# A change to a kernel

A Trainium2 kernel in raw Bass. Each change is traced through the code before it is run; then its result is given, and at the end why.

## The inputs

From the reference program:

~~~python
D_MODEL = 1024
BATCH = 1
SEQ = 512
DEPTH = 2
EPS = 1e-6
NEG_INF = -1e30
FORCED_SCORE = 1e9
NSA_HEADS = 8
NSA_KV_GROUPS = 2
NSA_HEAD_DIM = 64
CMP_BLOCK = 32
CMP_STRIDE = 16
CMP_HIDDEN = 256
SEL_BLOCK = 64
SEL_TOP_N = 16
WINDOW = 512
NSA_Q_BLOCK = 64
MLA_HEADS = 8
MLA_Q_RANK = 256
MLA_KV_RANK = 128
MLA_NOPE_DIM = 64
MLA_ROPE_DIM = 32
MLA_V_DIM = 64
ROPE_THETA = 10000.0
ATTN_Q_BLOCK = 128
REL_BUCKETS = 32
REL_MAX_DIST = 128
CONV_WIDTH = 3
D_FF = 2816
N_EXPERTS = 8
TOP_K = 2
D_FF_EXPERT = 1408
MOE_ROW_BLOCK = 256
NSA_Q_W = NSA_HEADS * NSA_HEAD_DIM
NSA_KV_W = NSA_KV_GROUPS * NSA_HEAD_DIM
NSA_GATE_W = NSA_HEADS * 3
EVEN_IN_SIZES = (NSA_Q_W,) + (NSA_KV_W,) * 6 + (NSA_GATE_W, MLA_Q_RANK, MLA_KV_RANK, MLA_ROPE_DIM)
EVEN_IN_W = sum(EVEN_IN_SIZES)
MIX_OUT_W = NSA_HEADS * NSA_HEAD_DIM + MLA_HEADS * MLA_V_DIM
DEPTH_2 = 1
CHUNK = 64
D_MIX = D_MODEL
LRU_WIDTH = D_MIX // 4
LRU_HEADS = 4
LRU_HEAD_DIM = LRU_WIDTH // LRU_HEADS
CONV_WIDTH_2 = 4
def setup_inputs(seed=0):
    out = dict(first_inputs(seed))
    for name, value in second_inputs(seed + 1).items():
        if name != "x":
            out[name + "_2"] = value
    return out
def setup_inputs(seed=0):
    import zlib
    import numpy as np
    out = dict(_drawn_inputs(seed))
    spreads = {}
    factors = {'nsa_q_norm': 6.854,
     'nsa_k_norm': 3.498,
     'mla_cq_norm': 3.376,
     'mla_ckv_norm': 3.224,
     'mla_q_norm': 4.216,
     'mla_k_norm': 4.639,
     'moe_b_router': 2.858,
     'norm1_g_2': 3.114,
     'lru_ba_2': 64.0,
     'lru_bx_2': 22.343,
     'lru_norm_g_2': 15.873,
     'fox_qnorm_g_2': 7.646,
     'fox_knorm_g_2': 7.891,
     'fox_norm_g_2': 14.781,
     'rwkv_w2_2': 8.0,
     'rwkv_a0_2': 5.802,
     'rwkv_kk_2': 145.45,
     'rwkv_ka_2': 6.065,
     'rwkv_ln_g_2': 33.444,
     'rwkv_ln_b_2': 35.089,
     'norm2_g_2': 3.843,
     'router_gb_2': 36.051,
     'router_eb_2': 37.465,
     'conv_b_2': 2.739}
    for name, (base, spread) in spreads.items():
        noise = np.random.default_rng([zlib.crc32(name.encode()), seed]).standard_normal(out[name].shape)
        drawn = base * np.exp(spread * noise) if base else spread * noise
        out[name] = jnp.asarray(drawn.astype(out[name].dtype))
    for name, factor in factors.items():
        out[name] = (out[name] * factor).astype(out[name].dtype)
    return out
~~~

## The kernel

This version passes the check below. Parts that the changes do not touch are left out, as marked.

~~~python
import math
from contextlib import ExitStack, contextmanager
import numpy as np
import concourse.bass as bass
from concourse import mybir
F32 = mybir.dt.float32
F32R = mybir.dt.float32r
ALU = mybir.AluOpType
ACT = mybir.ActivationFunctionType
AX = mybir.AxisListType
P = 128
SEQ, DM = 512, 1024
NT = SEQ // P
KD = DM // P
# ... lines 15 to 17 left out
def stage(nc, name, sems):
    handles = {s: nc.alloc_semaphore(f"{name}_{s}") for s in sems.split()}
    with nc.Block(name=name, no_gpsimd_drain=True) as block:
        yield block, handles
    nc.clear_and_free_semaphores(list(handles.values()))
    nc.all_engine_barrier(sem_only=True)
# ... lines 24 to 35 left out
def stay_busy(nc, C, n, bank=7):
    for _ in range(n):
        nc.tensor.matmul(C.PS[:, bank, 0:P], C.ident[:, :], C.ones[:, :], start=True, stop=True)
def norm_transpose(nc, C, x, gain, xnT, xs, name, loads=None, gain_loaded=None, clear=None, ahead=None):
    with ExitStack() as mem, stage(nc, name, "squared_a squared_v mean root rstd scaled turned placed") as (block, s):
        ss = mem.enter_context(nc.sbuf_tensor(name + "_ss", [P, 4, NT], F32))
        PS = C.PS
# ... lines 43 to 47 left out
        def _(act):
            for t in (0, 1):
                nc.scalar.activation(xs[:, t], x[:, t], ACT.Square, accum_out=ss[:, 0, t:t + 1]).then_inc(s["squared_a"], 1)
            act.wait_ge(s["mean"], 1)
            nc.scalar.activation(ss[:, 2], ss[:, 1], ACT.Sqrt).then_inc(s["root"], 1)
            act.wait_ge(s["rstd"], 1)
            for t in range(NT):
                nc.scalar.activation(xs[:, t], x[:, t], ACT.Copy, scale=ss[:, 3, t:t + 1]).then_inc(s["scaled"], 1)
# ... lines 56 to 58 left out
        def _(dve):
            for t in (2, 3):
                nc.vector.tensor_tensor_reduce(out=xs[:, t], in0=x[:, t], in1=x[:, t], scale=1.0, scalar=0.0, op0=ALU.mult,
                                               op1=ALU.add, accum_out=ss[:, 0, t:t + 1]).then_inc(s["squared_v"], 1)
            dve.wait_ge(s["squared_a"], 2)
            dve.wait_ge(s["squared_v"], 2)
            nc.vector.tensor_scalar(ss[:, 1], ss[:, 0], 1.0 / DM, EPS, ALU.mult, ALU.add).then_inc(s["mean"], 1)
            dve.wait_ge(s["root"], 1)
            nc.vector.reciprocal(ss[:, 3], ss[:, 2]).then_inc(s["rstd"], 1)
# ... lines 68 to 71 left out
            for t in range(NT):
                dve.wait_ge(s["turned"], t + 1)
# ... lines 74 to 78 left out
        def _(pe):
            keep_awake(nc, C)
            for t in range(NT):
                pe.wait_ge(s["scaled"], t + 1)
                for k in range(KD):
                    ins = nc.tensor.transpose(PS[:, 2 * t + k // 4, (k % 4) * P:(k % 4 + 1) * P],
                                              xs[:, t].rearrange("p (m k) -> p k m", k=KD)[:, k], C.ident[:, :])
                ins.then_inc(s["turned"], 1)
# ... lines 87 to 94 stand in the diff
            loads(sp)
            for t in range(NT):
                sp.wait_ge(s["scaled"], t + 1)
                sp.dma_start(rows_kept[t * P:(t + 1) * P], xs[:, t]).then_inc(kept, 16)
        @block.gpsimd
        def _(pool):
            constants(Steps(pool, s["made"]))
        def half(t, h):
            return xnT[:, 4 * h:4 * h + 4, t * P:(t + 1) * P], PS[:, 2 * (t % 3) + h].rearrange("p (k c) -> p k c", k=4)
        @block.scalar
        def _(act):
            for t in (0, 1):
                nc.scalar.activation(xnT[:, 2 * t:2 * t + 2].rearrange("p a b -> p (a b)"), x[:, t], ACT.Square,
                                     accum_out=ss[:, 0, t:t + 1]).then_inc(s["squared_a"], 1)
            act.wait_ge(s["mean"], 1)
            nc.scalar.activation(ss[:, 2], ss[:, 1], ACT.Sqrt).then_inc(s["root"], 1)
            for t in range(NT):
                act.wait_ge(s["turned"], t + 1)
                for h in ((0, 1) if t < 2 else (0,)):
                    ins = nc.scalar.activation(*half(t, h), ACT.Copy)
                ins.then_inc(s["placed_a"], 1)
        @block.vector
        def _(dve):
            for t in (2, 3):
                nc.vector.tensor_tensor_reduce(out=xnT[:, 2 * t:2 * t + 2].rearrange("p a b -> p (a b)"), in0=x[:, t], in1=x[:, t],
                                               scale=1.0, scalar=0.0, op0=ALU.mult, op1=ALU.add,
                                               accum_out=ss[:, 0, t:t + 1]).then_inc(s["squared_v"], 1)
            dve.wait_ge(s["squared_a"], 2)
            dve.wait_ge(s["squared_v"], 2)
            nc.vector.tensor_scalar(ss[:, 1], ss[:, 0], 1.0 / DM, EPS, ALU.mult, ALU.add).then_inc(s["mean"], 1)
            dve.wait_ge(s["root"], 1)
            nc.vector.reciprocal(ss[:, 3], ss[:, 2]).then_inc(s["rstd"], 1)
            dve.wait_ge(s["rstd"], 1)
            dve.wait_ge(*loaded)
            for t in range(NT):
                nc.vector.scalar_tensor_tensor(out=xs[:, t], in0=x[:, t], scalar=ss[:, 3, t:t + 1], in1=gain,
                                               op0=ALU.mult, op1=ALU.mult).then_inc(s["scaled"], 1)
# ... lines 132 to 139 stand in the diff
            def turn(t):
                pe.wait_ge(s["scaled"], t + 1)
                if t >= 3:
                    pe.wait_ge(s["placed_a"], t - 2)
                for k in range(KD):
                    ins = nc.tensor.transpose(PS[:, 2 * (t % 3) + k // 4, (k % 4) * P:(k % 4 + 1) * P],
                                              xs[:, t].rearrange("p (m k) -> p k m", k=KD)[:, k], C.ident[:, :])
                ins.then_inc(s["turned"], 1)
            def logits(t):
                pe.wait_ge(s["placed_a"], t + 1)
# ... lines 150 to 164 stand in the diff
        if loads is not None:
            @block.sync
            def _(sp):
                loads(sp)
        @block.tensor
        def _(pe):
            for n, (pairs, rows, cols, take) in enumerate(jobs):
                if ready is not None:
# ... lines 173 to 189 left out
def norm_features(nc, C, name, groups, eps=EPS):
# ... lines 191 to 193 left out
    with ExitStack() as mem, stage(nc, name, "squared summed logged rstd steps normed") as (block, s):
# ... lines 195 to 198 left out
        PS = C.PS
# ... lines 200 to 217 left out
        def _(act):
            act.wait_ge(s["squared"], 1)
            for batch in batches:
# ... lines 221 to 227 left out
                for g in batch:
                    rows, n = part(groups[g]["src"][0])
                    act.wait_ge(s["logged"], g + 1)
                    nc.scalar.activation(rs[rows, g % (2 * B), 0:n], rs[rows, g % (2 * B), 0:n], ACT.Exp,
                                         scale=-0.5).then_inc(s["rstd"], 1)
# ... lines 233 to 244 left out
        def _(dve):
            step = Steps(dve, s["steps"])
            def newton(gs, k):
                for g in gs:
                    rows, n = part(groups[g]["src"][0])
                    y, t, N = rs[rows, g % (2 * B), 0:n], tt[rows, g % 2, 0:n], groups[g]["n"]
                    if k == 0:
                        dve.wait_ge(s["rstd"], g + 1)
# ... lines 253 to 270 left out
def attention(nc, C, name, jobs, loads=None, beside=None):
# ... lines 272 to 275 left out
    with ExitStack() as mem, stage(
            nc, name, "scored biased maxed exped inv coef scaled turned placed valued stored " + (beside.sems if beside else "")) as (block, s):
# ... lines 278 to 281 left out
        PS = C.PS
# ... lines 283 to 294 left out
        def _(pe):
# ... lines 296 to 315 left out
            def values(m, kb):
                both = jobs[2 * m], jobs[2 * m + 1]
                bank, start, stop = 5 + both[0]["bank"], both[0]["start"], both[0]["stop"]
# ... lines 319 to 324 left out
                            nc.tensor.matmul(PS[job["rows"], bank, :], job["first"][0], job["first"][1], start=True, stop=False)
                for n, job in enumerate(both):
                    ins = nc.tensor.matmul(PS[job["rows"], bank, kb * P:SEQ], job["v"](kb), pT[:, (2 * m + n) % 4, kb, kb * P:SEQ],
                                           start=kb == 0 and start and job["first"] is None, stop=kb == NT - 1 and stop)
# ... lines 329 to 345 left out
        def _(act):
            def exps(u):
# ... lines 348 to 383 left out
        def _(dve):
# ... lines 385 to 397 left out
            def coef(u):
                job, i = jobs[u // NT], u % NT
                dve.wait_ge(s["exped"], u + 1)
                at = slice(u % 8, u % 8 + 1)
# ... lines 402 to 448 left out
    return nc.alloc_sbuf_tensor_at(name, shape, F32R, offset=nc.sbuf_base - size)
def f32(ap):
    return ap.bitcast(F32)
# ... lines 452 to 458 left out
        PS = C.PS
# ... lines 460 to 493 left out
def split_features(nc, C, name, xnT, xL, xH, jobs, plain=(), chained=False, loads=None, wH=None):
# ... lines 495 to 499 left out
        PS = C.PS
# ... lines 501 to 570 left out
def gated_parts(nc, C, name, xnT, x, parts, F, wg, wu, wd):
    NF = F // P
    ND = 2 * NF
    UR, DR = 4, NF
# ... lines 575 to 579 left out
    with ExitStack() as mem:
        def sb(n, shape, dt=F32R):
            return mem.enter_context(nc.sbuf_tensor(name + n, shape, dt))
# ... lines 583 to 590 left out
        PS = C.PS
# ... lines 592 to 603 left out
        block, s = mem.enter_context(stage(nc, name, sems))
        @block.sync
        def _(sp):
# ... lines 607 to 609 left out
            for e in range(parts):
                for c in range(NF):
                    before = c - UR + NF if c >= UR else last_user[c % UR]
                    if e or c >= UR:
                        sp.wait_ge(s["up_free"], e * NF + before + 1)
# ... lines 615 to 733 left out
class RouteTiles:
    def __init__(self, nc, mem, name, NC, NE, NW, OVER, V):
        def sb(n, shape, dt=F32):
            return mem.enter_context(nc.sbuf_tensor(name + n, shape, dt))
        self.nc, self.NE, self.CAP, self.OVER, self.NC, self.V = nc, NE, P + OVER, OVER, NC, V
        self.table, self.dests, self.ids = sb("_table", [P, 18], I32), sb("_dests", [P, NC, NT], U32), sb("_ids", [P, NT], U32)
        self.idx, self.xt = sb("_idx", [P, 1], U32), sb("_xt", [P, DM])
        self.idxo, self.xto = (sb("_idxo", [OVER, 1], U32), sb("_xto", [OVER, DM])) if OVER else (None, None)
        self.cw = sb("_cw", [P, NW]) if NW else None
        self.rel, self.last_slot = sb("_rel", [P, NC, NT]), sb("_last_slot", [P, P])
        self.x_come = nc.alloc_semaphore(name + "_x_come")
# ... lines 745 to 763 stand in the diff
        return make
def plan_passes(nc, C, name, tiles, hits, token_rows, kept, pick, weigh, exps, busy, weights=None, token_weights=None, ring=None):
    Q, NC, NE, CAP, OVER, V = 16, len(hits), tiles.NE, tiles.CAP, tiles.OVER, tiles.V
    table, dests = tiles.table, tiles.dests
    def sb(n, shape, m):
        return m.enter_context(nc.sbuf_tensor(name + n, shape, F32))
# ... lines 770 to 776 stand in the diff
        PS = C.PS
        flat = mask[:, :, :].rearrange("p t e -> p (t e)")
        @block.sync
        def _(sp):
            if ring is not None:
                sp.wait_ge(s["chosen"], 1)
                ring.first(sp, sp.value_load(table[0:1, Q + 1:Q + 2], min_val=0, max_val=NE - 1))
            if weights is not None:
                sp.wait_ge(s["weighed"], 1)
                sp.dma_start(token_weights.rearrange("(t p) e -> p t e", p=P), weights).then_inc(s["weights_kept"], 16)
                sp.wait_ge(s["weights_kept"], 16)
        @block.gpsimd
        def _(pool):
            pool.wait_ge(kept, 16 * NT)
            pool.wait_ge(s["indexed"], 1)
            nc.gpsimd.indirect_dma_start(out=tiles.xt[:, :], out_offset=None, in_=token_rows,
                                         in_offset=bass.IndirectOffsetOnAxis(ap=tiles.idx[:, 0:1], axis=0)).then_inc(tiles.x_come, 16)
            if OVER:
                nc.gpsimd.indirect_dma_start(out=tiles.xto[:, :], out_offset=None, in_=token_rows,
                                             in_offset=bass.IndirectOffsetOnAxis(ap=tiles.idxo[:, 0:1], axis=0)).then_inc(tiles.x_come, 16)
        @block.tensor
        def _(pe):
            stay_busy(nc, C, busy[0])
            pe.wait_ge(s["masked"], 1)
            nc.tensor.matmul(PS[:, 0, 0:NT * NE], C.ones[:, :], flat, start=True, stop=True).then_inc(s["counted"], 1)
            nc.tensor.matmul(PS[:, 1, 0:NT * NE], tiles.before[:, :], flat, start=True, stop=False)
            for j in range(1, NT):
                ins = nc.tensor.matmul(PS[:, 1, j * NE:NT * NE], C.ones[:, :], flat[:, 0:(NT - j) * NE], start=False, stop=j == NT - 1)
            ins.then_inc(s["placed"], 1)
            stay_busy(nc, C, busy[1])
# ... lines 807 to 820 stand in the diff
            exps(act, s)
        @block.vector
        def _(dve):
            step = Steps(dve, s["steps"])
            pick(step)
            if NC == 2:
                nc.vector.tensor_tensor(mask[:, :, :], hits[0][:, :, :], hits[1][:, :, :], ALU.add).then_inc(s["masked"], 1)
            else:
                nc.vector.tensor_copy(mask[:, :, :], hits[0][:, :, :]).then_inc(s["masked"], 1)
# ... lines 830 to 833 left out
            if OVER:
# ... lines 835 to 841 left out
                nc.vector.tensor_copy(table[:, Q + 1:Q + 2], lead[:, :]).then_inc(s["chosen"], 1)
                nc.vector.tensor_scalar(first, rank, float(CAP), None, ALU.mult)
                step(nc.vector.tensor_scalar(wide, rank, float(V), float(OVER), ALU.is_lt, ALU.mult))
# ... lines 845 to 852 left out
                step(nc.vector.scalar_tensor_tensor(out=t[:, 3], in0=t[:, 3], scalar=float(CAP), in1=wide, op0=ALU.mult, op1=ALU.subtract))
# ... lines 854 to 862 left out
                step(nc.vector.scalar_tensor_tensor(out=place[:, :, :], in0=past[:, 3], scalar=float(OVER), in1=past[:, 4], op0=ALU.mult, op1=ALU.add))
            else:
# ... lines 865 to 869 left out
                step(nc.vector.tensor_scalar(t[:, 3], t[:, 3], float(CAP), None, ALU.mult))
# ... lines 871 to 873 left out
            for c in range(NC):
                ins = nc.vector.tensor_tensor(own[:, c], place[:, :, :], hits[c][:, :, :], ALU.mult)
            step(ins)
            step(nc.vector.tensor_reduce(at[:, :, :], own[:, :, :, :], AX.X, ALU.add))
            shape = [P, NC * NT, CAP]
            nc.vector.tensor_tensor(hot[:, :, :], bcast(at[:, :, :].rearrange("p c t -> p (c t)").unsqueeze(2), shape),
                                    bcast(tiles.slot[:, :].unsqueeze(1), shape), ALU.is_equal).then_inc(s["hot"], 1)
            nc.vector.tensor_copy(dests[:, :, :], at[:, :, :])
            fixed = NE - 1.0 if OVER else -1.0
            nc.vector.tensor_scalar(t[:, 0, 0:1], t[:, 1, NE - 1:NE], -float(CAP), -float(CAP) * fixed, ALU.mult, ALU.add).then_inc(s["last"], 1)
            full = [P, Q, NE]
            if OVER:
                nc.vector.tensor_tensor(eq[:, :, :], bcast(rank.unsqueeze(1), full), bcast(tiles.qi[:, :].unsqueeze(2), full), ALU.is_equal)
                step(nc.vector.tensor_tensor(le[:, :, :], bcast(cum8.unsqueeze(1), full), bcast(tiles.qi[:, :].unsqueeze(2), full), ALU.is_le))
                step(nc.vector.tensor_tensor(eq[:, :, :], eq[:, :, :], bcast(index.unsqueeze(1), full), ALU.mult))
                step(nc.vector.tensor_tensor(le[:, :, :], le[:, :, :], eq[:, :, :], ALU.add))
            else:
                step(nc.vector.tensor_tensor(le[:, :, :], bcast(t[:, 1].unsqueeze(1), full), bcast(tiles.qi[:, :].unsqueeze(2), full), ALU.is_le))
            step(nc.vector.tensor_reduce(tf[:, :], le[:, :, :], AX.X, ALU.add))
            step(nc.vector.tensor_scalar(tf[:, :], tf[:, :], NE - 1.0, None, ALU.min))
            dve.wait_ge(s["last"], 1)
            nc.vector.tensor_scalar(tiles.rel[:, :, :], at[:, :, :], t[:, 0, 0:1], None, ALU.add)
# ... lines 896 to 904 stand in the diff
                dve.wait_ge(s["spread"], 1)
                nc.vector.tensor_copy(tiles.cw[:, :], PS[:, 4, 0:weights.shape[2]])
    return Q
def top_pair(nc, step, scores, tiles, t, one, two, rest, shape):
    first_max(nc, step, scores, tiles.index[:, :, :], tiles.low[:, :, :], t[:, 0], t[:, 1], one[:, :, :], shape)
    step(nc.vector.scalar_tensor_tensor(out=rest[:, :, :], in0=one[:, :, :], scalar=NEG, in1=scores, op0=ALU.mult, op1=ALU.add))
    first_max(nc, step, rest[:, :, :], tiles.index[:, :, :], tiles.low[:, :, :], t[:, 2], t[:, 1], two[:, :, :], shape)
class ExpertWeights:
# ... lines 913 to 925 left out
    def down(self, tile, i, ring):
        return tile[:, i % ring, 0:self.size(i)].rearrange("p (r f) -> p r f", f=DM)
    def columns(self, tile, i, ring, kk):
        flat = tile[:, i % ring, 0:self.size(i)]
# ... lines 930 to 951 left out
def sorted_passes(nc, C, name, x, xnT, ring, tiles, Q, NE, F, NW, OVER, V, least, weights, store_tile=None):
# ... lines 953 to 955 left out
    CAP = P + OVER
    G = P // OVER if OVER else 1
    made_rows = C.made_rows[name]
    token_rows = C.token_rows[name]
# ... lines 960 to 962 left out
    NC = len(chunks)
    part = F // NW if NW else F
    pieces = [[(max(f, j * part), min(f + n, (j + 1) * part), j) for j in range(max(NW, 1)) if max(f, j * part) < min(f + n, (j + 1) * part)]
              for f, n in chunks]
    NI, S = len(items), 3 if OVER else 4
    after = lambda offset, last=NI - 1: {min(4 * c + offset, last): c for c in range(NC)}
# ... lines 969 to 976 left out
    def before(over):
# ... lines 978 to 981 left out
    with ExitStack() as mem, stage(nc, name, sems) as (block, s):
        def sb(n, shape, dt=F32R):
            return mem.enter_context(nc.sbuf_tensor(name + n, shape, dt))
        wH, wL = sb("_wH", [P, S, HK * 512]), sb("_wL", [P, S, HK * 512])
        hTH, hTL, xgH, xgL = sb("_hTH", [P, NF, P]), sb("_hTL", [P, NF, P]), sb("_xgH", [P, KD, P]), sb("_xgL", [P, KD, P])
        xt, idx, xto, idxo, cw = tiles.xt, tiles.idx, tiles.xto, tiles.idxo, tiles.cw
# ... lines 988 to 1001 left out
        PS, used = C.PS, s["used"]
# ... lines 1003 to 1013 left out
        def _(pool):
            def gather_next(q, over):
                pool.dma_start(idx[:, :], slots[q + 1, 0:P]).then_inc(s["idx_come"], 16)
                if over:
                    pool.dma_start(idxo[:, :], slots[q + 1, P:CAP]).then_inc(s["idx_come"], 16)
                pool.wait_ge(s["idx_come"], before(over)(q, 16 * NA, 16) + 16 * (NA if over else 1))
                pool.sem_inc(s["issued"], 1)
                nc.gpsimd.indirect_dma_start(out=xt[:, :], out_offset=None, in_=token_rows,
                                             in_offset=bass.IndirectOffsetOnAxis(ap=idx[:, 0:1], axis=0)).then_inc(x_come, 16)
                if NW:
                    nc.gpsimd.indirect_dma_start(out=cwt[:, :], out_offset=None, in_=C.token_weights,
                                                 in_offset=bass.IndirectOffsetOnAxis(ap=idx[:, 0:1], axis=0)).then_inc(s["cw_come"], 16)
                if over:
                    nc.gpsimd.indirect_dma_start(out=xto[:, :], out_offset=None, in_=token_rows,
                                                 in_offset=bass.IndirectOffsetOnAxis(ap=idxo[:, 0:1], axis=0)).then_inc(x_come, 16)
            def store(q, over):
                pool.wait_ge(s["o_act"], before(over)(q, NA, 1) + (NA if over else 1) + NA)
                pool.sem_inc(s["issued"], 1)
                pool.dma_start(go[q, 0:P], O[:, :]).then_inc(s["stored"], 16)
                for j in range(G if over else 0):
                    pool.dma_start(go[q, P:CAP, j * DM // G:(j + 1) * DM // G], Oo[j * OVER:(j + 1) * OVER, :]).then_inc(s["stored"], 16)
                pool.wait_ge(s["stored"], before(over)(q, 16 * NO, 16) + 16 * (NO if over else 1))
# ... lines 1036 to 1405 left out
def make_consts(nc, mem):
    C = Consts()
    C.PS = mem.enter_context(nc.psum_tensor("PS", [P, 8, 512], F32))
    C.ident = mem.enter_context(nc.sbuf_tensor("ident", [P, P], F32))
    C.ones = mem.enter_context(nc.sbuf_tensor("ones", [P, P], F32))
    C.ones64 = mem.enter_context(nc.sbuf_tensor("ones64", [P, P], F32))
    C.causal = mem.enter_context(nc.sbuf_tensor("causal", [P, P], F32))
    C.one = mem.enter_context(nc.sbuf_tensor("one", [P, 1], F32))
    C.root_of_one = mem.enter_context(nc.sbuf_tensor("root_of_one", [P, 1], F32))
    C.gains = mem.enter_context(nc.sbuf_tensor("gains", [P, 3, KD], F32))
    C.gains_come = nc.alloc_semaphore("gains_come")
# ... lines 1417 to 1421 left out
NH, HD = 8, 64
CMP_L, CMP_S = 32, 16
NCMP = (SEQ - CMP_L) // CMP_S + 1
MQK, ROT = 96, 32
# ... lines 1426 to 1451 left out
def head_of_row():
    pick = np.zeros((P, 6, NH), np.float32)
# ... lines 1454 to 1467 left out
def mixer_even(nc, C, D, x, xnT):
    with ExitStack() as mem:
        def sb(name, shape, m=mem):
            return m.enter_context(nc.sbuf_tensor("ev_" + name, shape, F32))
# ... lines 1472 to 1484 left out
        T = sb("T", [P, NH, 2 * P])
        ring = low_alias(nc, "ev_ring", [P, 2, KD, P])
# ... lines 1487 to 1491 left out
        pieces = [(Q0, KC0), (KC0, KS0), (KS0, KW0), (KW0, CQ0), (CQ0, EV_W)]
        with ExitStack() as memB:
# ... lines 1494 to 1500 left out
            with ExitStack() as memW:
# ... lines 1502 to 1535 left out
                with ExitStack() as m0, stage(nc, "start", "zeroed ident squared_a squared_v mean root rstd scaled turned made copied") as (block, s):
# ... lines 1537 to 1555 left out
                    def _(pool):
                        step = Steps(pool, s["zeroed"])
                        step(nc.gpsimd.memset(C.ident[:, :], 0.0))
                        nc.gpsimd.affine_select(out=C.ident[:, :], in_=C.ident[:, :], compare_op=ALU.not_equal, fill=1.0,
                                                base=0, pattern=[[-1, P]], channel_multiplier=1).then_inc(s["ident"], 1)
# ... lines 1561 to 1565 left out
                        step(nc.gpsimd.affine_select(out=C.causal[:, :], in_=C.causal[:, :], compare_op=ALU.is_ge, fill=NEG,
                                                     base=0, pattern=[[-1, P]], channel_multiplier=1))
# ... lines 1568 to 1587 left out
                        nc.vector.tensor_scalar(ss[:, 1], ss[:, 0], 1.0 / DM, EPS, ALU.mult, ALU.add).then_inc(s["mean"], 1)
# ... lines 1589 to 1607 left out
                            nc.tensor.matmul(PS[0:NH, 5 + i, :], relb[:, :], E[:, i * SEQ:(i + 1) * SEQ], start=True, stop=True)                                 .then_inc(s["made"], 1)
# ... lines 1609 to 1655 left out
        pick, spread = sb("pick", [P, 6, NH]), sb("spread", [NH, 6, P])
# ... lines 1657 to 1659 left out
        def fill(sp):
# ... lines 1661 to 1666 left out
            for k in range(2):
# ... lines 1668 to 1670 left out
                for e in range(2):
                    rope, turned = (uq[:, k, a + e * P:a + (e + 1) * P].rearrange("p (j d) -> p j d", d=ROT) for a in (SEQ, SEQ + 2 * P))
# ... lines 1673 to 1711 left out
def norms_and_hidden(nc, C, groups, kc, vc, X, pos, pair, w1, hid, hid4, gate, gq, gm, flip, flip32, loaded, small, load_table):
# ... lines 1713 to 1715 left out
    with ExitStack() as mem, stage(nc, "ev_hidden", "ready spread X_taken squared summed logged rstd steps normed hid_made gelu sigmoid copied made") as (block, s):
# ... lines 1717 to 1720 left out
        PS = C.PS
# ... lines 1722 to 1729 left out
        def _(pool):
# ... lines 1731 to 1738 left out
            step = Steps(pool, s["made"])
            for tile in (flip, flip32):
                step(nc.gpsimd.memset(tile, 0.0))
            step(nc.gpsimd.affine_select(out=flip, in_=flip, compare_op=ALU.not_equal, fill=1.0,
                                         base=-(P - 1), pattern=[[1, P]], channel_multiplier=1))
            step(nc.gpsimd.affine_select(out=flip32, in_=flip32, compare_op=ALU.not_equal, fill=1.0,
                                         base=-31, pattern=[[-32, 4], [1, 32]], channel_multiplier=1))
            pool.wait_ge(s["sigmoid"], 1)
            g0 = gate[:, 0].rearrange("p (h b) -> p h b", b=3)[:, :, 0]
            nc.gpsimd.affine_select(out=g0, in_=g0, compare_op=ALU.is_ge, fill=0.0, base=-(CMP_L - 1),
                                    pattern=[[0, NH]], channel_multiplier=1)
# ... lines 1750 to 1843 left out
def compressed_scores(nc, C, q, qz, kc_gain, kcT, hid, hid4, w2, vblk, T, Tr, TcT, flip, flip32, gate, pcT, none, loaded):
    with ExitStack() as mem, stage(nc, "ev_compressed", "keys keys_taken squared summed logged rstd steps normed turned_table values table_taken values_taken "
                                   "scored kept_a kept_v by_token lowered exped summed_up weighed turned zeroed queries") as (block, s):
        def sb(name, shape):
            return mem.enter_context(nc.sbuf_tensor("ev_cs_" + name, shape, F32))
        st, sc = sb("st", [P, 2, SEQ]), sb("sc", [P, 2, NT, 4, 32])
        sq, rs, tt, ec, m = sb("sq", [P, 64]), sb("rs", [P, 64]), sb("tt", [P, 64]), sb("ec", [P, 1]), sb("m", [P, 3, 32])
        PS = C.PS
        rows = sc[:, :, :, :, :].rearrange("p g t h c -> p (g t h) c")
# ... lines 1853 to 1952 left out
def latent_heads(nc, C, cq, ckv, kr, uq, ukv, gm, cosT, sinT, turn, pick, spread, qm, km, vm, loaded, filled):
    N = MQK
    with ExitStack() as mem, stage(nc, "ev_latent_heads", "zeroed made squared q_copied k_copied q_cos k_cos k_sin k_turned q_sin "
                                   "q_turned logged exped steps q_rstd k_rstd q_roped k_roped q_done k_done v_taken moved") as (block, s):
        def sb(name, shape):
            return mem.enter_context(nc.sbuf_tensor("lh_" + name, shape, F32))
# ... lines 1959 to 1962 left out
        PS = C.PS
# ... lines 1964 to 1980 left out
        def _(pe):
            made = [0]
            def bank():
# ... lines 1984 to 1996 left out
                nc.tensor.matmul(bank(), ukv[:, m * P:(m + 1) * P], ckv, start=True, stop=True).then_inc(s["made"], 1)
            def k_rope(i):
                nc.tensor.matmul(bank(), turn[HD:MQK, i], kr[HD:MQK, :], start=True, stop=True).then_inc(s["made"], 1)
            def value(t):
                nc.tensor.matmul(bank(), ckv[:, t * P:(t + 1) * P], ukv[:, SEQ:2 * SEQ], start=True, stop=True).then_inc(s["made"], 1)
            def spread_out(i, w):
                nc.tensor.matmul(bank(), spread[:, w], rs[:, i], start=True, stop=True).then_inc(s["made"], 1)
# ... lines 2004 to 2033 left out
            nc.tensor.matmul(sums, C.ones[0:ROT, 0:NH], sq[0:ROT, 10], start=False, stop=True).then_inc(s["made"], 1)
# ... lines 2035 to 2140 left out
def mixer_odd(nc, C, D, x, xnT):
    TAPS = 3
    with ExitStack() as mem:
        def sb(name, shape, m=mem):
            return m.enter_context(nc.sbuf_tensor("od_" + name, shape, F32))
# ... lines 2146 to 2201 left out
def first_max(nc, step, scores, index, low, top, at, hit, shape):
    step(nc.vector.tensor_reduce(top, scores, AX.X, ALU.max))
    step(nc.vector.tensor_tensor(hit, scores, bcast(top.unsqueeze(2), shape), ALU.is_equal))
    step(nc.vector.scalar_tensor_tensor(out=hit, in0=hit, scalar=-16.0, in1=index, op0=ALU.mult, op1=ALU.add))
    step(nc.vector.tensor_reduce(at, hit, AX.X, ALU.min))
    step(nc.vector.tensor_tensor(hit, low, bcast(at.unsqueeze(2), shape), ALU.is_equal))
def moe_top2(nc, C, D, x, xnT):
    NE, F = D["moe_w_gate"].shape[1], D["moe_w_gate"].shape[3]
# ... lines 2210 to 2212 left out
    with ExitStack() as mem:
        def sb(name, shape, m=mem):
            return m.enter_context(nc.sbuf_tensor("moe_" + name, shape, F32))
        loaded, kept = nc.alloc_semaphore("moe_loaded"), nc.alloc_semaphore("moe_kept")
        ring = ExpertWeights(nc, mem, "moe_pass", F, cut(gv), cut(uv), lambda e: dv[e], 0)
        tiles = RouteTiles(nc, mem, "moe_plan", 2, NE, 0, 32, 5)
        one, two, pair = sb("one", [P, NT, NE]), sb("two", [P, NT, NE]), sb("pair", [P, 5, NT])
        with ExitStack() as front:
            wr, br, score = sb("wr", [P, KD, NE], front), sb("br", [P, NE], front), sb("score", [P, NT, NE], front)
# ... lines 2222 to 2228 left out
            constants = tiles.constants(front, "moe_plan", NE)
            def pick(step):
                top_pair(nc, step, score[:, :, :], tiles, pair, one, two, rest, shape)
            def weigh(dve, step, s):
                nc.vector.tensor_tensor(pair[:, 3], pair[:, 2], pair[:, 0], ALU.subtract).then_inc(s["paired"], 1)
                dve.wait_ge(s["exped"], 1)
                step(nc.vector.tensor_scalar(pair[:, 1], pair[:, 4], 1.0, None, ALU.add))
                step(nc.vector.reciprocal(pair[:, 0], pair[:, 1]))
                step(nc.vector.tensor_tensor(pair[:, 2], pair[:, 4], pair[:, 0], ALU.mult))
            def exps(act, s):
# ... lines 2239 to 2245 stand in the diff
        nc.all_engine_barrier(sem_only=True)
def ffn(nc, C, D, x, xnT):
    parts = 2
    F = D["ffn_w_gate"].shape[2] // parts
    gv, uv = (D[n][0].rearrange("(p k) (e f) -> e p k f", k=KD, f=F) for n in ("ffn_w_gate", "ffn_w_up"))
    dv = D["ffn_w_down"][0].rearrange("(e c p) d -> e p c d", e=parts, p=P)
    gated_parts(nc, C, "ffn", xnT, x, parts, F, lambda e: gv[e], lambda e: uv[e], lambda e: dv[e])
def moe_groups(nc, C, D, x, xnT, store_tile):
    NE, F = D["exp_w_gate_2"].shape[1], D["exp_w_gate_2"].shape[3]
    NG = D["router_gw_2"].shape[2]
    PG = NE // NG
    gv, uv = (D[n][0].rearrange("(g h e) (p k) f -> g h p k e f", g=NG, h=2, k=KD) for n in ("exp_w_gate_2", "exp_w_up_2"))
    dv = D["exp_w_down_2"][0].rearrange("(g e) (c p) d -> g p (e c) d", g=NG, p=P)
    with ExitStack() as mem:
        def sb(name, shape, m=mem):
            return m.enter_context(nc.sbuf_tensor("hm_" + name, shape, F32))
        loaded, kept = nc.alloc_semaphore("hm_loaded"), nc.alloc_semaphore("hm_kept")
        ring = ExpertWeights(nc, mem, "hm_pass", PG * F, lambda e, c: gv[e, c], lambda e, c: uv[e, c], lambda e: dv[e], PG)
        tiles = RouteTiles(nc, mem, "hm_plan", 1, NG, PG, 0, 0)
        with ExitStack() as front:
            wr, br, score = sb("wr", [P, KD, NG + NE], front), sb("br", [P, NG + NE], front), sb("score", [P, NT, NG + NE], front)
            xs, gx = sb("xs", [P, NT, DM], front), sb("gx", [P, DM], front)
            def loads(sp):
# ... lines 2269 to 2272 left out
                ring.first(sp, 0)
# ... lines 2274 to 2276 left out
            one, two, rest = (sb(n, [P, NT, PG], front) for n in ("one", "two", "rest"))
            pair = sb("pair", [P, 5, NT], front)
            shape, inner = [P, NT, NG], [P, NT, PG]
            def pick(step):
                first_max(nc, step, score[:, :, 0:NG], tiles.index[:, :, :], tiles.low[:, :, :], t[:, 0], t[:, 1], group[:, :, :], shape)
            def weigh(dve, step, s):
                nc.vector.tensor_tensor(ex[:, :, :], score[:, :, 0:NG], bcast(t[:, 0].unsqueeze(2), shape), ALU.subtract).then_inc(s["paired"], 1)
# ... lines 2284 to 2300 left out
                nc.vector.tensor_tensor(w[:, :, :], one[:, :, :], bcast(t[:, 3].unsqueeze(2), inner), ALU.mult).then_inc(s["weighed"], 1)
            def exps(act, s):
# ... lines 2303 to 2307 left out
            Q = plan_passes(nc, C, "hm_plan", tiles, [group], C.token_rows["hm_pass"], kept, pick, weigh, exps, (5, 4, 20), w[:, :, :], C.token_weights)
        sorted_passes(nc, C, "hm_pass", x, xnT, ring, tiles, Q, NG, PG * F, PG, 0, 0, NG, None, store_tile)
        nc.clear_and_free_semaphores([loaded, kept, tiles.x_come, *ring.loaded])
# ... lines 2311 to 2322 left out
def second_inputs(nc, C, D, xnT, xH, win, W, WL, wfl, loaded, pieces, small, smalls, cols, taps, wa, wx, xa, ga, fq, fq_even, fk, fk_even, fv, fl, pm, yT, decay):
    xL, PS = C.xL, C.PS
    RH, NF, NV = 3, 4, NT + 1
# ... lines 2326 to 2333 left out
    sems = ("made taken x_high x_split high split steps act lam soft conv gated sigm la curve gap root lru squared summed logged rstd newton normed "
            "shifted mixed bent copied decayed placed begun")
    with ExitStack() as mem, stage(nc, "s_in", sems) as (block, s):
        def sb(n, shape, dt=F32):
            return mem.enter_context(nc.sbuf_tensor("s_in_" + n, shape, dt))
# ... lines 2339 to 2347 left out
        def weights(j):
# ... lines 2349 to 2617 left out
def mixer_second(nc, C, D, x, xnT):
    with ExitStack() as mem:
        def sb(name, shape, m=mem):
            return m.enter_context(nc.sbuf_tensor("s_" + name, shape, F32))
# ... lines 2622 to 2632 left out
        pieces = [(FV0, FL0), (XA0, FQ0), (FQ0, FK0), (FK0, FV0), (PC0, PC0 + 512), (PC0 + 512, IN_W)]
# ... lines 2634 to 2642 left out
        tiles = lambda n: D[n][0].rearrange("(i p) -> p i", p=P)
# ... lines 2644 to 2676 left out
        At, Bt, Kt, Rt, al, gl, bonus, rs, eLx, enL, eL = (
            memF.enter_context(nc.sbuf_tensor("rw_" + n, [P, 2, SEQ], F32)) for n in
# ... lines 2679 to 2701 left out
        self.nc, self.C, self.pm, self.p, self.cols, self.low = nc, C, pm, pm[:, :, 1:], cols, low
# ... lines 2703 to 2736 left out
        t, PS, p, low, C = self.nc.tensor, self.C.PS, self.p, self.low, self.C
# ... lines 2738 to 2771 left out
        a, PS, flat, cols = self.nc.scalar, self.C.PS, self.flat, self.cols
# ... lines 2773 to 2795 left out
        v, PS, flat, cols, p = self.nc.vector, self.C.PS, self.flat, self.cols, self.p
# ... lines 2797 to 2851 left out
        step(v.scalar_tensor_tensor(out=t, in0=t, scalar=-0.5 / FW, in1=y, op0=ALU.mult, op1=ALU.mult))
        step(v.scalar_tensor_tensor(out=y, in0=t, scalar=1.5, in1=y, op0=ALU.add, op1=ALU.mult))
# ... lines 2854 to 2856 left out
def rwkv(nc, C, D, yT, xnT, pm, cols, prep, spare, At, Bt, Kt, Rt, al, gl, bonus, eLx, enL, eL, masks, loads):
    PR, HH = 2, 4
    with ExitStack() as mem:
        def sb(name, shape, m=mem):
            return m.enter_context(nc.sbuf_tensor("rw_" + name, shape, F32))
        p = pm[:, :, 1:]
        with ExitStack() as m:
# ... lines 2864 to 2874 left out
            S = sb("S", [P, 9, PR, HD], m)
# ... lines 2876 to 2888 left out
            def kept(T, t):
# ... lines 2890 to 2905 left out
            def turned(by, need, parts, take):
                return job(by, need, [(n // 2, slice(n % 2 * P, (n % 2 + 1) * P), full, part, C.ident[:, :], "turn", True)
                                      for n, part in enumerate(parts)], take)
            def by_token(t, qi):
                c = slice(t * P, (t + 1) * P)
                def take(ps):
                    v = ps[:, 0, 0:256].rearrange("p (b a d) -> p a b d", b=2, a=2)
                    if qi == 0:
                        nc.scalar.activation(rows4(AT, t), v, ACT.Copy)
                        return nc.scalar.activation(rows4(AN, t)[:, :, :, 0:HD], v, ACT.Copy)
                    return nc.scalar.activation(tok[:, t, qi - 1].rearrange("p (a b) d -> p a b d", a=2), v, ACT.Copy)
                return turned("A", (), [p[:, 4 + pr, c] if qi == 3 else (At, Bt, Kt)[qi][:, pr, c] for pr in range(PR)], take)
# ... lines 2918 to 2988 left out
            slot = [made_g[t] % 4 * 2 for t in tiles]
# ... lines 2990 to 3153 left out
        xnT = mem.enter_context(nc.sbuf_tensor("xnT", [P, KD, SEQ], F32))
        xL = low_alias(nc, "xnT_low", [P, KD, SEQ])
        C = make_consts(nc, mem)
        C.xL = xL
        def dram(name, shape, dt=F32):
            return nc.dram_tensor(name, shape, dt, kind="Internal").ap()
        most = {"moe_pass": 15 * 160 + 32, "hm_pass": 8 * P}
        C.slots = {n: dram(n + "_slots", [a, 1], U32) for n, a in most.items()}
        C.made_rows = {n: dram(n + "_made", [a, DM]) for n, a in most.items()}
        C.token_rows = {n: dram(n + "_tokens", [SEQ, DM]) for n in most}
        C.token_weights = dram("hm_pass_token_weights", [SEQ, 4])
# ... lines 3165 to 3188 left out
~~~

## The check

Each version is built for the chip and then run in the instruction-level simulator with its race detector on. The run must end, and the outputs must be finite and agree with the reference within bounds. A version can fail by a data race, a semaphore race, a deadlock, NaN or inf, wrong values, a read of memory that it has not written, or a refusal by the build. The simulator fills memory that was never written with NaN and refuses most reads of bytes that still belong to an earlier tile.

## Change 1, to the kernel above

~~~diff
--- before.py
+++ after.py
@@ -87,8 +87,9 @@
             pe.wait_ge(s["placed"], 1)
             stay_busy(nc, C, 12, 0)
 def norm_route(nc, C, name, x, xs, xnT, gain, w, bias, score, n, loads, loaded, rows_kept, kept, constants):
-    with ExitStack() as mem, stage(nc, name, "squared_a squared_v mean root rstd scaled turned placed_a placed_v logit made") as (block, s):
+    with ExitStack() as mem, stage(nc, name, "squared_a squared_v mean root rstd scaled turned placed_a placed_v logit kept by_token made") as (block, s):
         ss = mem.enter_context(nc.sbuf_tensor(name + "_ss", [P, 4, NT], F32))
+        lg = mem.enter_context(nc.sbuf_tensor(name + "_lg", [n, SEQ], F32))
         PS = C.PS
         @block.sync
         def _(sp):
@@ -132,8 +133,11 @@
             for t in (2, 3):
                 dve.wait_ge(s["turned"], t + 1)
                 nc.vector.tensor_copy(*half(t, 1)).then_inc(s["placed_v"], 1)
-            dve.wait_ge(s["logit"], 1)
-            nc.vector.tensor_tensor(score[:, :, :], PS[:, 6, 0:NT * n].rearrange("p (t n) -> p t n", n=n),
+            for a in range(2):
+                dve.wait_ge(s["logit"], 2 * a + 2)
+                nc.vector.tensor_copy(lg[:, 2 * a * P:(2 * a + 2) * P], PS[0:n, 6 + a, 0:2 * P]).then_inc(s["kept"], 1)
+            dve.wait_ge(s["by_token"], 1)
+            nc.vector.tensor_tensor(score[:, :, :], PS[:, 2, 0:NT * n].rearrange("p (t n) -> p t n", n=n),
                                     bcast(bias.unsqueeze(1), [P, NT, n]), ALU.add)
         @block.tensor
         def _(pe):
@@ -150,15 +154,21 @@
                 if t >= 2:
                     pe.wait_ge(s["placed_v"], t - 1)
                 for k in range(KD):
-                    ins = nc.tensor.matmul(PS[:, 6, t * n:(t + 1) * n], xnT[:, k, t * P:(t + 1) * P], w[:, k], start=k == 0, stop=k == KD - 1)
-                return ins
+                    ins = nc.tensor.matmul(PS[0:n, 6 + t // 2, t % 2 * P:(t % 2 + 1) * P], w[:, k], xnT[:, k, t * P:(t + 1) * P], start=k == 0, stop=k == KD - 1)
+                ins.then_inc(s["logit"], 1)
+            def by_token(t):
+                pe.wait_ge(s["kept"], t // 2 + 1)
+                return nc.tensor.transpose(PS[:, 2, t * n:(t + 1) * n], lg[:, t * P:(t + 1) * P], C.ident[0:n, 0:n])
             keep_awake(nc, C)
             stay_busy(nc, C, 16)
             turn(0)
             for t in range(1, NT):
                 turn(t)
                 logits(t - 1)
-            logits(NT - 1).then_inc(s["logit"], 1)
+            logits(NT - 1)
+            for t in range(NT):
+                ins = by_token(t)
+            ins.then_inc(s["by_token"], 1)
 def products(nc, C, name, jobs, ready=None, chained=False, loads=None):
     with stage(nc, name, "made taken steps") as (block, s):
         PS = C.PS
@@ -745,19 +755,22 @@
     def constants(self, mem, name, n):
         def sb(s, shape):
             return mem.enter_context(self.nc.sbuf_tensor(name + s, shape, F32))
-        self.before, self.qi, self.slot, self.token = sb("_before", [P, P]), sb("_qi", [P, 16]), sb("_slot", [P, self.CAP]), sb("_token", [P, NT])
+        self.before, self.qi, self.slot, self.token = sb("_before", [P, P]), sb("_qi", [P, 16]), sb("_slot", [P, self.CAP]), mem.enter_context(self.nc.sbuf_tensor(name + "_token", [P, NT, 2], F32R))
+        self.numbers = sb("_numbers", [P, NT, 2])
         self.full, self.index, self.low = sb("_full", [P, self.NE, 4]), sb("_index", [P, NT, n]), sb("_lowest", [P, NT, n])
         def make(step):
             g = self.nc.gpsimd
             loose = dict(allow_small_or_imprecise_dtypes=True)
             g.iota(self.ids[:, :], pattern=[[P, NT]], base=0, channel_multiplier=1)
-            g.iota(self.token[:, :], pattern=[[P, NT]], base=0, channel_multiplier=1, **loose)
+            g.iota(self.numbers[:, :, 0], pattern=[[0, NT]], base=0, channel_multiplier=1, **loose)
+            g.iota(self.numbers[:, :, 1], pattern=[[P, NT]], base=0, channel_multiplier=0, **loose)
             g.iota(self.qi[:, :], pattern=[[1, 16]], base=0, channel_multiplier=0, **loose)
             g.iota(self.slot[:, :], pattern=[[1, self.CAP]], base=0, channel_multiplier=0, **loose)
             g.iota(self.full[:, :, :], pattern=[[0, self.NE], [P, 4]], base=0, channel_multiplier=0, **loose)
             g.iota(self.last_slot[:, 0:P], pattern=[[1, P]], base=0, channel_multiplier=0, **loose)
             g.memset(self.before[:, :], 1.0)
             step(g.iota(self.index[:, :, :], pattern=[[0, NT], [1, n]], base=0, channel_multiplier=0, **loose))
+            g.tensor_copy(self.token[:, :, :], self.numbers[:, :, :])
             step(g.tensor_scalar(self.low[:, :, :], self.index[:, :, :], 16.0, None, ALU.subtract))
             step(g.affine_select(out=self.before[:, :], in_=self.before[:, :], compare_op=ALU.is_gt, fill=0.0, base=0,
                                  pattern=[[1, P]], channel_multiplier=-1))
@@ -770,7 +783,9 @@
     with ExitStack() as m2, stage(nc, name, "masked counted chosen placed hot last found indexed paired exped weighed weights_kept spread steps") as (block, s):
         mask, cnt, t, more = sb("_mask", [P, NT, NE], m2), sb("_cnt", [P, NE], m2), sb("_t", [P, 4, NE], m2), sb("_more", [P, NE, 4], m2)
         le, tf, place = sb("_le", [P, Q, NE], m2), sb("_tf", [P, Q], m2), sb("_place", [P, NT, NE], m2)
-        own, at, hot = sb("_own", [P, NC, NT, NE], m2), sb("_at", [P, NC, NT], m2), sb("_hot", [P, NC * NT, CAP], m2)
+        own, at = sb("_own", [P, NC, NT, NE], m2), sb("_at", [P, NC, NT], m2)
+        hot = m2.enter_context(nc.sbuf_tensor(name + "_hot", [P, NC * NT, CAP], F32R))
+        pieces = sb("_pieces", [P, 2, 2], m2)
         if OVER:
             gt, rk, past, eq = sb("_gt", [P, NE, NE], m2), sb("_rk", [P, 8, NE], m2), sb("_past", [P, 5, NT, NE], m2), sb("_eq", [P, Q, NE], m2)
             lead = sb("_lead", [P, 1], m2)
@@ -807,14 +822,14 @@
             pe.wait_ge(s["hot"], 1)
             for rows, bank, a, b in ((P, 2, 0, P), (OVER, 3, P, CAP)):
                 for i in range(NC * NT if rows else 0):
-                    ins = nc.tensor.matmul(PS[0:rows, bank, 0:1], hot[:, i, a:b], tiles.token[:, i % NT:i % NT + 1],
+                    ins = nc.tensor.matmul(PS[0:rows, bank, 0:2], hot[:, i, a:b], tiles.token[:, i % NT],
                                            start=i == 0, stop=i == NC * NT - 1)
             ins.then_inc(s["found"], 1)
             stay_busy(nc, C, busy[2])
             if weights is not None:
                 pe.wait_ge(s["weighed"], 1)
                 for i in range(NT):
-                    ins = nc.tensor.matmul(PS[:, 4, 0:weights.shape[2]], hot[:, i, 0:P], weights[:, i], start=i == 0, stop=i == NT - 1)
+                    ins = nc.tensor.matmul(PS[:, 4, 0:weights.shape[2]], f32(hot[:, i, 0:P]), weights[:, i], start=i == 0, stop=i == NT - 1)
                 ins.then_inc(s["spread"], 1)
         @block.scalar
         def _(act):
@@ -896,9 +911,13 @@
             nc.vector.tensor_copy(table[:, 0:Q], tf[:, :])
             nc.vector.tensor_scalar(table[:, Q:Q + 1], t[:, 1, NE - 1:NE], fixed, None, ALU.add)
             dve.wait_ge(s["found"], 1)
-            ins = nc.vector.tensor_copy(tiles.idx[:, :], PS[:, 2, 0:1])
+            ins = nc.vector.tensor_copy(pieces[:, 0], PS[:, 2, 0:2])
             if OVER:
-                ins = nc.vector.tensor_copy(tiles.idxo[:, :], PS[0:OVER, 3, 0:1])
+                ins = nc.vector.tensor_copy(pieces[0:OVER, 1], PS[0:OVER, 3, 0:2])
+            step(ins)
+            ins = nc.vector.tensor_tensor(tiles.idx[:, :], pieces[:, 0, 0:1], pieces[:, 0, 1:2], ALU.add)
+            if OVER:
+                ins = nc.vector.tensor_tensor(tiles.idxo[:, :], pieces[0:OVER, 1, 0:1], pieces[0:OVER, 1, 1:2], ALU.add)
             ins.then_inc(s["indexed"], 1)
             weigh(dve, step, s)
             if weights is not None:
@@ -2239,7 +2258,7 @@
                 act.wait_ge(s["paired"], 1)
                 nc.scalar.activation(pair[:, 4], pair[:, 3], ACT.Exp).then_inc(s["exped"], 1)
             norm_route(nc, C, "moe_norm", x, xs, xnT, gx[:, :], wr, br[:, :], score, NE, loads, (loaded, 48), C.token_rows["moe_pass"], kept, constants)
-            Q = plan_passes(nc, C, "moe_plan", tiles, [one, two], C.token_rows["moe_pass"], kept, pick, weigh, exps, (10, 20, 16), ring=ring)
+            Q = plan_passes(nc, C, "moe_plan", tiles, [one, two], C.token_rows["moe_pass"], kept, pick, weigh, exps, (10, 16, 16), ring=ring)
         w1, w2 = pair[:, 0], pair[:, 2]
         sorted_passes(nc, C, "moe_pass", x, xnT, ring, tiles, Q, NE, F, 0, 32, 5, 8, (w1, w2))
         nc.clear_and_free_semaphores([loaded, kept, tiles.x_come, *ring.loaded])
~~~

### Trace

**Step 1. The hunks, in order.**
- `norm_route` head: adds semaphores `kept` and `by_token`, and tile `lg` `[n, 512]` F32, 2048 bytes per partition.
- DVE part: two copies from banks 6 and 7 (`PS[0:n, 6 + a, 0:2 * P]`) into `lg`. The bias add now reads bank 2.
- PE part: `logits(t)` swaps its operands, writes `[n, 128]` into bank `6 + t // 2`, and increments `logit` every tile. `by_token(t)` transposes `lg` back into bank 2.
- `constants`: `token` becomes F32R `[P, NT, 2]`, filled by a Pool copy from new F32 `numbers`.
- `plan_passes`: `hot` becomes F32R; `pieces` `[P, 2, 2]` is new.
- PE there: finding matmuls are two columns wide; the weights matmul takes `f32(hot...)`.
- DVE there: PSUM goes to `pieces`, then an add into `idx` and `idxo`.
- `moe_top2`: `busy[1]` goes from 20 to 16.

**Step 2. Do the swapped logits have the right shape?** `w[:, k]` is `[P, n]`, stationary, K=128 and M=n. `xnT[:, k, t*P:(t+1)*P]` moves 128 columns. The output is `[n, 128]`, which `PS[0:n, 6 + t // 2, t % 2 * P:(t % 2 + 1) * P]` matches: t=0 bank 6 columns 0-127, t=1 bank 6 columns 128-255, t=2 bank 7 columns 0-127, t=3 bank 7 columns 128-255. All fit in 512 columns.

The t=1 group opens with `start` and clears written-bits over bank 6, quadrant 0. The PSUM page of the Trainium skill says such a start clears bits, not data. The t=0 group has already had its k=7 matmul by then, so nothing is lost.

**Step 3. Bank 7 was the busy bank.** `stay_busy(nc, C, 16)` writes `PS[:, 7, 0:P]`. It is issued before `turn(0)` on the same queue, and the TensorE page states that matmuls start and complete in program order. Logits t=2 therefore overwrite it later, with a fresh start. `keep_awake` has its body left out, but it too is issued before `turn(0)`. No busy matmul follows the logits in this stage.

**Step 4. Counting `logit` and `kept`.** PE order is turn0, turn1, logits0, turn2, logits1, turn3, logits2, logits3, by_token 0..3. `logit` reaches 1, 2, 3, 4.
- DVE a=0 waits for 2: bank 6 is complete. PE may then be in turn3 (banks 0, 1) or logits2 (bank 7), never bank 6.
- DVE a=1 waits for 4: bank 7 is complete. PE then writes only bank 2.
- `by_token(t)` waits `kept >= t // 2 + 1`: 1, 1, 2, 2. The copies write `lg` columns 0-255 and 256-511, the ranges those transposes read.

Each wait has one incrementing engine. Can a cycle form? DVE first waits `turned` 3 and 4, and turn3 needs only `scaled` and `placed_a >= 1`. Logits2 and logits3 need `placed_v` 1 and 2, both produced before DVE reaches the `logit` waits. Then kept follows logit and by_token follows kept; the chain runs forward.

**Step 5. Is bank 2 free for `by_token`?** turn1 wrote banks 2 and 3. ACT reads both halves for t=1 (`(0, 1) if t < 2`) and increments `placed_a` to 2. `logits(1)` waits `placed_a >= 2` on the PE queue before any `by_token`. turn2 uses banks 4, 5 and turn3 uses 0, 1. ACT's remaining reads are banks 4 and 0, DVE's are 5, 1, 6 and 7. The final DVE read of bank 2 waits for `by_token`, incremented on the last transpose. No collision appears.

**Step 6. Transpose legality and layout.** Input `[n, 128]`, identity `C.ident[0:n, 0:n]`, output `[128, n]` at columns `t*n`. Everything is F32, as in the existing turns. Row p of column `t*n + e` is the logit of token `t*128 + p` for expert e, matching the `"p (t n) -> p t n"` view. `C.ident` comes from the earlier start stage and this stage's turns already use it. The contraction over k keeps its order, so router scores barely move, if at all.

**Step 7. Names and space.** The semaphore parameter `kept` is not overwritten: the new one lives in `s["kept"]`, named `moe_norm_kept`, apart from `moe_kept`. `lg` lives only for the norm stage. The later `plan_passes` stage sits on the same `front` tiles and holds `hot` alone at 8·160·4 = 5120 bytes for moe, and 4·128·4 = 2048 plus `le`, `t`, `mask` and others for hm. That exceeds `ss` and `lg` together for moe, and roughly so for hm. Growth in the planning stage itself is tens of bytes.

**Step 8. The token constants.** `numbers[:, :, 0]` gets p (pattern step 0, channel multiplier 1), and `numbers[:, :, 1]` gets 128·t, so the pair sums to `t*128 + p`, the old value. Does the copy read unfinished iotas? `step(g.iota(self.index...))` stands between. The body of `Steps` is left out, but the existing `affine_select` on `before` depends on the same step to cover an earlier `memset`. The copy is unstepped itself, but `step(g.tensor_scalar(self.low...))` follows, then the stage barrier; PE reads `token` a stage later.

**Step 9. F32R values and operands.** 0..127, 0, 128, 256, 384 and the 0/1 of `hot` carry at most seven significant bits, so reduced mantissa loses nothing. Both operands of the finding matmul are F32R. Each was written as F32R, `hot` by DVE `is_equal` and `token` by the Pool copy. The width is 2, not 1, and the slice `tiles.token[:, i % NT]` is `[P, 2]` contiguous. Output `[128, 2]` in bank 2; for OVER=32, `[32, 2]` in bank 3. With OVER=0, `rows` is 0 and the inner loop has no trips. The Trainium skill does not state a width rule for this dtype.

The weights matmul pairs F32 `weights` with `f32(hot[:, i, 0:P])`, a bitcast to F32 of exact 0/1 words. The module-level `f32` is printed, so dtypes agree there.

**Step 10. The index add.** `pieces[:, 0]` `[P, 2]` is copied from bank 2 after `found`; `pieces[0:OVER, 1]` from bank 3. `step(ins)` waits on the later copy, and DVE is FIFO, the form the surrounding code uses for pairs. Then idx = column 0 + column 1, in SBUF, same start partition, F32 in and U32 out, whole numbers at most 511. An unfilled slot gives 0 + 0 = 0, as before. Only written rows of `pieces[:, 1]` are read. `indexed` rides the last add; Pool gathers after it. For hm the last `ins` is the idx add itself.

**Step 11. `busy[1]` = 16.** Four fewer filler matmuls in bank 7, which no printed plan line reads. No semaphore depends on their number.

**Step 12. Weighing.** No fault emerges. The riskiest new access is the transpose into bank 2, formerly a turn bank, closed by `pe.wait_ge(s["placed_a"], t + 1)` at t=1. The remaining doubt is a builder rule on F32R production by Pool or narrow F32R matmuls, which would be a refusal. The forecast is a pass.

Verdict before the run: it passes the check (chance of passing: 85 in 100).

### Result

The version passed the check. It also gave the right result on a Trainium2 chip.

## Why change 1 passed

A near version failed with a data race:

~~~text
PsumBankConflict: PSUM bank conflict (core 0): DVE READ(PS) and the earlier PE WRITE(PS) both use PSUM bank 6, partitions 0-31, and nothing orders them: the earlier instruction is PE instruction #3908 and engine DVE is only synchronized with PE instructions through #3900.
Prior Instruction I-8740 :  PE Matmult out=[dt.float32@PS_set+3328:[[4096, 8], [1, 128]]] in=[dt.float32@xnT_set+3840:[[4096, 128], [1, 128]], dt.float32@moe_wr_set+56:[[64, 128], [1, 8]]] start_tensor_calc=False stop_tensor_calc=True tile_size=(128, 32) tile_position=(0, 0)  update:S[moe_norm_logit]++1
[cut]
~~~

From that version to this one:

~~~diff
--- before.py
+++ after.py
@@ -134,9 +134,9 @@
                 dve.wait_ge(s["turned"], t + 1)
                 nc.vector.tensor_copy(*half(t, 1)).then_inc(s["placed_v"], 1)
-            for t in range(NT):
-                dve.wait_ge(s["logit"], t + 1)
-                nc.vector.tensor_copy(lg[:, t * P:(t + 1) * P], PS[0:n, 6, t * P:(t + 1) * P]).then_inc(s["kept"], 1)
+            for a in range(2):
+                dve.wait_ge(s["logit"], 2 * a + 2)
+                nc.vector.tensor_copy(lg[:, 2 * a * P:(2 * a + 2) * P], PS[0:n, 6 + a, 0:2 * P]).then_inc(s["kept"], 1)
             dve.wait_ge(s["by_token"], 1)
-            nc.vector.tensor_tensor(score[:, :, :], PS[:, 7, 0:NT * n].rearrange("p (t n) -> p t n", n=n),
+            nc.vector.tensor_tensor(score[:, :, :], PS[:, 2, 0:NT * n].rearrange("p (t n) -> p t n", n=n),
                                     bcast(bias.unsqueeze(1), [P, NT, n]), ALU.add)
         @block.tensor
@@ -155,9 +155,9 @@
                     pe.wait_ge(s["placed_v"], t - 1)
                 for k in range(KD):
-                    ins = nc.tensor.matmul(PS[0:n, 6, t * P:(t + 1) * P], w[:, k], xnT[:, k, t * P:(t + 1) * P], start=k == 0, stop=k == KD - 1)
+                    ins = nc.tensor.matmul(PS[0:n, 6 + t // 2, t % 2 * P:(t % 2 + 1) * P], w[:, k], xnT[:, k, t * P:(t + 1) * P], start=k == 0, stop=k == KD - 1)
                 ins.then_inc(s["logit"], 1)
             def by_token(t):
-                pe.wait_ge(s["kept"], t + 1)
-                return nc.tensor.transpose(PS[:, 7, t * n:(t + 1) * n], lg[:, t * P:(t + 1) * P], C.ident[0:n, 0:n])
+                pe.wait_ge(s["kept"], t // 2 + 1)
+                return nc.tensor.transpose(PS[:, 2, t * n:(t + 1) * n], lg[:, t * P:(t + 1) * P], C.ident[0:n, 0:n])
             keep_awake(nc, C)
             stay_busy(nc, C, 16)
~~~

The easiest place to break is DVE reading logits out of a PSUM bank while PE still writes that bank. Here `PS[0:n, 6 + t // 2, t % 2 * P:(t % 2 + 1) * P]` puts tiles 0 and 1 in bank 6 and tiles 2 and 3 in bank 7, and `dve.wait_ge(s["logit"], 2 * a + 2)` lets DVE read a bank only after its last writer (2, then 4).

The near version kept all four tiles in bank 6 and read tile t after `logit` t + 1. Its message shows this: output offset 3328 = 6·512 + 256 is tile 2, and moving offset 3840 = 7·512 + 256 is its k=7 matmul. DVE was synchronized only through #3900, eight instructions earlier: likely the last transpose of `turn(3)`, through the `turned` wait. The read is likely tile 0 or 1. Disjoint columns do not help: the PSUM page forbids two engines in one bank and quadrant at once, and the message applies the same rule.

Bank 7 now holds logits, so the transposes moved to bank 2. `by_token(0)` needs only `kept` 1, and in bank 7 it could meet DVE's second copy (not run). Bank 2's earlier ACT reads are closed by `pe.wait_ge(s["placed_a"], t + 1)`.

The trace in hindsight. Step 4 decided it: bank 6 complete at `logit` 2, bank 7 at 4. One statement there is false: at a=0 "PE may then be in turn3 (banks 0, 1)". DVE has already passed its `turned` wait for 4, so turn3 is complete; PE can only be in logits2 or logits3, both bank 7. The conclusion stands. Step 12 ranked the bank 2 transpose riskiest, while the near version's race was on bank 6, which step 4 closes. Steps 8 and 10 lean on the left-out body of `Steps`, and step 3 on that of `keep_awake`. The pass in the simulator settles the doubt about F32R from Pool and the two-column matmuls for the build; the chip run gave the right result as well.

To carry over. When a consumer on another engine starts reading PSUM results piece by piece, check that every wait covers the last write to the whole bank and quadrant, not just to the columns read, or that the later writes there wait for the read, and check the same for whatever is moved into a bank freed or taken by the change.
